# A change to a kernel

A Trainium2 kernel in Tile for eight cores. Each change is traced through the code before it is run; then its result is given, and at the end why.

## The inputs

From the reference program:

~~~python
D_MODEL = 1024
BATCH = 1
SEQ = 256
DEPTH = 2
GRID_W = 64
CTX_LEN = 256
HEAD_DIM = 64
N_HEADS_A = 8
N_KV_A = 2
N_HEADS_B = 8
N_KV_B = 2
G_A = N_HEADS_A // N_KV_A
G_B = N_HEADS_B // N_KV_B
QA = N_HEADS_A * HEAD_DIM
KVA = N_KV_A * HEAD_DIM
QB = N_HEADS_B * HEAD_DIM
KVB = N_KV_B * HEAD_DIM
IN_PROJ_WIDTH = QA + 2 * KVA + QB + 2 * KVB
IN_SPLITS = (QA, QA + KVA, QA + 2 * KVA, QA + 2 * KVA + QB, QA + 2 * KVA + QB + KVB)
MIX_OUT_WIDTH = QA + QB
WINDOW = 128
Q_BLOCK = 128
ROPE_THETA = 10000.0
ATTN_SCALE = HEAD_DIM ** -0.5
CONV_WIDTH = 3
D_FF = 2816
N_EXPERTS = 8
TOP_K = 2
D_FF_EXPERT = 3584
N_ADA = 6
EPS = 1e-6
N_ATTN_LAYERS = (DEPTH + 1) // 2
N_CONV_LAYERS = DEPTH // 2
kernel_name = 'hybrid_dit_gqa_window_shortconv_moe'
_drawn_inputs = setup_float32
def setup_float32(seed: int = 0) -> dict:
    key = jax.random.key(0)
    ks = jax.random.split(key, 25)
    f32 = jnp.float32
    D = D_MODEL
    NE, NO = N_ATTN_LAYERS, N_CONV_LAYERS
    def nrm(k, shape, scale):
        return jax.random.normal(k, shape, f32) * scale
    return {
        'x': nrm(ks[0], (BATCH, SEQ, D), 1.0),
        'c': nrm(ks[1], (BATCH, D), 1.0),
        'ctx': nrm(ks[2], (BATCH, CTX_LEN, D), 1.0),
        'c_ctx': nrm(ks[3], (D,), 1.0),
        'ada_w': nrm(ks[4], (DEPTH, D, N_ADA * D), 0.5 * D ** -0.5),
        'ada_b': nrm(ks[5], (DEPTH, N_ADA * D), 0.01),
        'norm1_g': 1.0 + nrm(ks[6], (DEPTH, D), 0.05),
        'norm2_g': 1.0 + nrm(ks[7], (DEPTH, D), 0.05),
        'attn_w_in': nrm(ks[8], (NE, D, IN_PROJ_WIDTH), D ** -0.5),
        'attn_w_out': nrm(ks[9], (NE, MIX_OUT_WIDTH, D), MIX_OUT_WIDTH ** -0.5),
        'qnorm_a': 1.0 + nrm(ks[10], (NE, HEAD_DIM), 0.05),
        'knorm_a': 1.0 + nrm(ks[11], (NE, HEAD_DIM), 0.05),
        'qnorm_b': 1.0 + nrm(ks[12], (NE, HEAD_DIM), 0.05),
        'knorm_b': 1.0 + nrm(ks[13], (NE, HEAD_DIM), 0.05),
        'sink_b': nrm(ks[14], (NE, N_HEADS_B), 0.5),
        'ffn_w_gate': nrm(ks[15], (NE, D, D_FF), D ** -0.5),
        'ffn_w_up': nrm(ks[16], (NE, D, D_FF), D ** -0.5),
        'ffn_w_down': nrm(ks[17], (NE, D_FF, D), D_FF ** -0.5),
        'conv_w_in': nrm(ks[18], (NO, D, 3 * D), D ** -0.5),
        'conv_w': nrm(ks[19], (NO, CONV_WIDTH, D), CONV_WIDTH ** -0.5),
        'conv_w_out': nrm(ks[20], (NO, D, D), D ** -0.5),
        'router_w': nrm(ks[21], (NO, D, N_EXPERTS), D ** -0.5),
        'moe_w_gate': nrm(ks[22], (NO, N_EXPERTS, D, D_FF_EXPERT), D ** -0.5),
        'moe_w_up': nrm(ks[23], (NO, N_EXPERTS, D, D_FF_EXPERT), D ** -0.5),
        'moe_w_down': nrm(ks[24], (NO, N_EXPERTS, D_FF_EXPERT, D), D_FF_EXPERT ** -0.5),
    }
def setup_float32(seed=0):
    import zlib
    import numpy as np
    out = dict(_drawn_inputs(seed))
    spreads = {}
    factors = {'qnorm_a': 8.0, 'knorm_a': 8.0, 'qnorm_b': 8.0, 'knorm_b': 8.0, 'sink_b': 8.0}
    for name, (base, spread) in spreads.items():
        noise = np.random.default_rng([zlib.crc32(name.encode()), seed]).standard_normal(out[name].shape)
        drawn = base * np.exp(spread * noise) if base else spread * noise
        out[name] = jnp.asarray(drawn.astype(out[name].dtype))
    for name, factor in factors.items():
        out[name] = (out[name] * factor).astype(out[name].dtype)
    return out
def setup_inputs():
    return {k: jnp.asarray(v).astype(jnp.bfloat16) for k, v in setup_float32(0).items()}
~~~

## The kernel

This version passes the check below. Parts that the changes do not touch are left out, as marked.

~~~python
import numpy as np
from concourse import mybir
import concourse.bass as bass
S8 = ("core_a", "core_b", "hbm")
BF = mybir.dt.bfloat16
F32 = mybir.dt.float32
I32 = mybir.dt.int32
ACTF = mybir.ActivationFunctionType
OP = mybir.AluOpType
AX = mybir.AxisListType
G8 = [list(range(8))]
EPS = 1e-6
NEG = -1.0e30
FT = [(0, 128), (128, 128), (256, 96)]
def input_shard_spec():
    return {
        "c": (None, S8),
        "c_ctx": (S8,),
        "ada_w": (None, S8, None),
        "attn_w_out": (None, None, S8),
        "ffn_w_gate": (None, None, S8),
        "ffn_w_up": (None, None, S8),
# ... lines 23 to 31 left out
    half = 32
# ... lines 33 to 47 left out
def const_bf():
    import ml_dtypes
    i = np.arange(128)
    ident = np.eye(128, dtype=np.float32)
    tri = (i[:, None] < i[None, :]).astype(np.float32)
    bd = (i[:, None] // 64 == i[None, :] // 64).astype(np.float32)
    return np.concatenate([ident, tri, bd], axis=1).astype(ml_dtypes.bfloat16)
def const_masks():
    import ml_dtypes
    i = np.arange(128)
    le = np.where(i[None, :] <= i[:, None], 0.0, NEG)
    ge = np.where(i[None, :] >= i[:, None], 0.0, NEG)
    b = np.concatenate([le, ge], axis=1)
    return np.concatenate([np.zeros_like(b), b], axis=0).astype(ml_dtypes.bfloat16)
def const_flags():
    f = np.zeros((2, 128, 4), np.float32)
    f[0, :, 0] = 1.0
    f[0, :, 2] = NEG
    f[1, :, 1] = 1.0
    return f.reshape(256, 4)
def kernel(tc, ins, outs):
    nc = tc.nc
    V, S, P, T, Y = nc.vector, nc.scalar, nc.gpsimd, nc.tensor, nc.sync
    out = outs[0]
    def gather(dst, src, pattern="R p f -> S p R f", kind="repeat"):
        with tc.collective(replica_groups=G8, shared_outs=[dst], sems=1) as cc:
            (recv,) = cc.sems
            inc = cc.remote_dma_broadcast_einops(dst, src, remote_sem=recv, **{kind: pattern})
            cc.wait_inc(recv, inc, acquire=[dst])
    def after(inst, gate):
        tc.add_manual_dep(inst.ins, gate.ins.name, mybir.DependencyInfo(mybir.DependencyClass.Sync, mybir.DependencyReason.DATA), reason="phase")
    def load(out, in_, gate=None, eng=Y):
        i = eng.dma_start(out=out, in_=in_)
        if gate is not None:
            after(i, gate)
        return i
# ... lines 84 to 87 left out
    with tc.sbuf_pool(name="big", bufs=1) as bigp, tc.sbuf_pool(name="sb", bufs=1) as pool, tc.psum_pool(name="ps", bufs=7) as pp, tc.psum_pool(name="pw", bufs=1) as pw, tc.manual_schedule(engines={mybir.EngineType.PE, mybir.EngineType.Activation, mybir.EngineType.DVE, mybir.EngineType.SP}):
        def big(shape, dt, name, kb):
            return bigp.tile(shape, dt, name=name, offset=int(kb * 1024))
        def rcv(shape=(128, 8, 256), dt=BF, name="rcv"):
            small = shape[2] < 64
            return pool.tile(list(shape), dt, name=name, tag="rcs" if small else "rcv", bufs=2)
        def snd():
            return pool.tile([128, 8, 256], BF, name="snd", tag="snd", bufs=2)
        def sb(shape, dt, name, **kw):
            return pool.tile(shape, dt, name=name, **kw)
        def bank(dt=F32):
            return pp.tile([128, 512 if dt == F32 else 1024], dt, name="bank", tag="bank")
        wgv = ins["moe_w_gate"][0, 0].rearrange("(k p) f -> p k f", p=128)
        wuv = ins["moe_w_up"][0, 0].rearrange("(k p) f -> p k f", p=128)
        wdv = ins["moe_w_down"][0, 0].rearrange("(f p) d -> p f d", p=128)
        SLOTS = [0, 1, 2, 3, 4, 13, 14, 15, 16, 17, 12, 11, 8, 9, 10, 5, 6, 7, 0, 1, 2]
        chunks = []
        halves = [0]
        def stream(n, gate=None):
            for _ in range(n):
                g, sub = divmod(halves[0], 6)
                half, kind = divmod(sub, 3)
                i = 3 * g + kind
                halves[0] += 1
                if not half:
                    chunks.append(big([128, 4, 1024] if kind == 2 else [128, 8, 512], BF, "wch%d" % i, 8 * SLOTS[i]))
                w = chunks[i]
                if kind == 2:
                    load(w[:, 2 * half:2 * half + 2], wdv[:, 4 * g + 2 * half:4 * g + 2 * half + 2, :], gate)
                else:
                    o = g * 512 + half * 256
                    load(w[:, :, half * 256:half * 256 + 256], (wgv, wuv)[kind][:, :, o:o + 256], gate)
        c2 = sb([128, 2], BF, "c2")
        ada = [big([128, 6144], BF, "ada0", 64), big([128, 6144], BF, "ada1", 76)]
        cbf = sb([128, 384], BF, "cbf")
        xx = big([128, 4, 1024], BF, "xx", 88)
        vecs = sb([128, 128], BF, "vecs")
        win = big([128, 8, 320], BF, "win", 112)
        w3 = ins["attn_w_in"][0].rearrange("(k p) n -> p k n", p=128)
        pv = V.partition_id()
# ... lines 128 to 142 left out
        ident, tri, bdiag = [cbf[:, i * 128:(i + 1) * 128] for i in range(3)]
        zer = sb([128, 512], BF, "zer")
        P.memset(zer[:], 0.0)
        epsc = sb([128, 1], F32, "epsc")
        P.memset(epsc[:], EPS)
        ones = sb([128, 128], BF, "ones")
        P.memset(ones[:], 1.0)
        onesf = sb([128, 128], F32, "onesf")
        P.memset(onesf[:], 1.0)
        mhalf = sb([128, 2], F32, "mhalf")
        P.memset(mhalf[:], -0.5)
        iota1 = sb([128, 256], F32, "iota1")
        P.iota(iota1[:], pattern=[[1, 256]], base=1, channel_multiplier=0, allow_small_or_imprecise_dtypes=True)
        wb = pw.tile([128, 512], F32, name="wb")
        def warm(n):
            for _ in range(n):
                T.matmul(wb[:, 128:512], zer[:, 0:128], zer[:, 0:384], start=True, stop=True)
        V.tensor_scalar(ec[:], ec[:], 1.0, None, op0=OP.add)
        V.reciprocal(ec[:], ec[:])
# ... lines 162 to 173 left out
        identf = sb([128, 128], F32, "identf")
# ... lines 175 to 213 left out
        def stats(h):
            sl = slice(2 * h, 2 * h + 2)
            S.activation(junk[:, 0], xx[:, 2 * h, :], ACTF.Square, accum_out=ssx[:, 2 * h:2 * h + 1])
            V.scalar_tensor_tensor(junk[:, 1], xx[:, 2 * h + 1, :], 1.0, xx[:, 2 * h + 1, :], op0=OP.mult, op1=OP.mult, accum_out=ssx[:, 2 * h + 1:2 * h + 2])
            S.activation(rs[:, sl], ssx[:, sl], ACTF.Ln, scale=1.0 / 1024, bias=epsc[:])
            S.activation(rs[:, sl], rs[:, sl], ACTF.Exp, scale=-0.5)
        def diags(h):
            sl = slice(2 * h, 2 * h + 2)
            V.tensor_copy(rsh[:, sl], rs[:, sl])
            V.tensor_tensor(rsl[:, sl], rs[:, sl], rsh[:, sl], op=OP.subtract)
            for t in (2 * h, 2 * h + 1):
                V.tensor_scalar(dgx[:, t, 0], ident, rs[:, t:t + 1], None, op0=OP.mult)
                V.tensor_scalar(dgx[:, t, 1], ident, rsl[:, t:t + 1], None, op0=OP.mult)
        def transp(h):
            tps = [bank() for _ in range(4)]
            for k in range(8):
                for t in range(2):
                    o = (k % 2) * 256 + t * 128
                    for e in range(2):
                        T.matmul(tps[k // 2][:, o:o + 128], xx[:, 2 * h + t, k * 128:(k + 1) * 128], dgx[:, 2 * h + t, e], start=(e == 0), stop=(e == 1))
            return tps
        def modulate(h, tps):
            j = 1 - h
            for k in range(8):
                src = tps[k // 2][:, (k % 2) * 256:(k % 2) * 256 + 256]
                dst = hT[:, k, 256 * h:256 * h + 256]
                if k % 2:
                    S.activation(dst, src, ACTF.Identity, scale=A0[:, k, j:j + 1], bias=m0[:, k, j:j + 1])
                else:
                    V.tensor_scalar(dst, src, A0[:, k, j:j + 1], m0[:, k, j:j + 1], op0=OP.mult, op1=OP.add)
# ... lines 244 to 333 left out
        for g in range(16, 48):
            T.matmul(wb[:, g - 16:g + 24], ada[0][:, g * 128:(g + 1) * 128], sc2p[:], start=True, stop=True)
        gb = V.tensor_copy(e1bs[:], wb[:, 0:32])
        e1br = rcv((128, 8, 32), F32, name="e1br")
        gather(e1br[:], e1bs[:])
        wgu = big([128, 8, 704], BF, "wgu", 40)
        load(wgu[:, :, 0:352], ins["ffn_w_gate"][0].rearrange("(k p) n -> p k n", p=128), gb)
        load(wgu[:, :, 352:704], ins["ffn_w_up"][0].rearrange("(k p) n -> p k n", p=128), gb)
        stream(1, gb)
        mx = sb([128, 4], F32, "mx")
        pr = big([128, 4, 512], BF, "pr", 136)
        skb = big([128, 4, 64], F32, "skb", 131)
        rd = big([128, 256], F32, "rd", 132)
        pT = big([128, 4, 4, 128], BF, "pT", 100)
        sps = []
        for qt in range(2):
            two = [bank(), bank()]
            sps.extend(two)
            kt = 3 - qt
            for h in range(2):
                hp = slice(64 * h, 64 * h + 64)
                T.matmul(two[h][:], qT[hp, qt * 128:(qt + 1) * 128], kT[hp, :], start=True, stop=False)
            for h in range(2):
                T.matmul(two[h][:, kt * 128:(kt + 1) * 128], ident, msk[:, qt], start=False, stop=True)
        tpp = [bank(BF), bank(BF)]
        po, pd = bank(), bank()
        skd = sb([128, 4], F32, "skd")
        def u_max(u):
            c = slice(u, u + 1)
            V.reduce_max(mx[:, c], sps[u][:], axis=AX.X)
            V.scalar_tensor_tensor(mx[:, c], mx[:, c], -0.125, s8[:, u % 2:u % 2 + 1], op0=OP.mult, op1=OP.min)
        def u_exp(u):
            S.activation(pr[:, u], sps[u][:], ACTF.Exp, scale=0.125, bias=mx[:, u:u + 1])
        def q_sink(qt):
            sl = slice(2 * qt, 2 * qt + 2)
            S.activation(skd[:, sl], skd[:, sl], ACTF.Exp)
            P.tensor_copy(skb[:, sl], skd[:, sl].unsqueeze(2).to_broadcast([128, 2, 64]))
        def q_sub(qt):
            sl = slice(2 * qt, 2 * qt + 2)
            V.tensor_tensor(skd[:, sl], mx[:, sl], s8[:], op=OP.subtract)
        def u_tr(u):
            for kt in range(4):
                o = (u // 2) * 512 + kt * 128
                T.transpose(tpp[u % 2][:, o:o + 128], pr[:, u, kt * 128:(kt + 1) * 128], ident)
        def u_ev(u, copy, lo=0, hi=512):
            o = (u // 2) * 512
            copy(pT[:, u].rearrange("p k q -> p (k q)")[:, lo:hi], tpp[u % 2][:, o + lo:o + hi])
        def q_den0(qt):
            for h in range(2):
                T.matmul(pd[64 * h:64 * h + 64, qt * 128:qt * 128 + 128], skb[:, 2 * qt + h], identf[:], start=True, stop=False)
        def q_den(qt):
            for kt in range(4):
                for h in range(2):
                    T.matmul(pd[64 * h:64 * h + 64, qt * 128:qt * 128 + 128], ones[:, 0:64], pT[:, 2 * qt + h, kt, :], start=False, stop=(kt == 3))
        def q_pv(qt):
            for kt in range(4):
                for h in range(2):
                    T.matmul(po[64 * h:64 * h + 64, qt * 128:qt * 128 + 128], vv[:, kt, :], pT[:, 2 * qt + h, kt, :], start=(kt == 0), stop=(kt == 3))
        def q_rec(qt):
            qs = slice(qt * 128, qt * 128 + 128)
            S.activation(rd[:, qs], pd[:, qs], ACTF.Ln)
            S.activation(rd[:, qs], rd[:, qs], ACTF.Exp, scale=-1.0)
        e1cs = sb([128, 48], F32, "e1cs")
        def e1c(lo, hi):
            for g in range(lo, hi):
                T.matmul(wb[:, g:g + 40], ada[1][:, g * 128:(g + 1) * 128], sc2p[:], start=True, stop=True)
        e1c(0, 24)
        u_max(0)
# ... lines 402 to 407 left out
        u_max(2)
        u_tr(1)
        q_sink(0)
        u_exp(2)
        u_max(3)
        u_tr(2)
        u_exp(3)
        q_sub(1)
        u_ev(0, V.tensor_copy)
        q_sink(1)
        u_ev(1, V.tensor_copy)
        u_ev(2, V.tensor_copy)
        u_tr(3)
        q_den0(0)
        q_den(0)
        q_pv(0)
        q_rec(0)
        u_ev(3, V.tensor_copy)
        q_den0(1)
        q_den(1)
        q_pv(1)
        q_rec(1)
        warm(4)
        S.preload_act_table_set("silu_and_others")
        V.tensor_copy(e1cs[:], wb[:, 0:48])
        e2s = pool.tile([128, 256], BF, name="e2s", tag="h1")
        mods = sb([128, 80], F32, "mods")
        m3 = mods[:].rearrange("p (j k) -> p j k", k=8)
        own = sb([128, 10], F32, "own")
        V.tensor_reduce(mods[:, 0:32], e1br[:].rearrange("p r c -> p c r"), axis=AX.X, op=OP.add)
        V.tensor_tensor(mods[:, 0:32], mods[:, 0:32], vT[:, 16:48], op=OP.add)
        Bf = sb([128, 8, 32], BF, "Bf")
        P.memset(Bf[:], 0.0)
        V.tensor_copy(Bf[:, :, 0], m3[:, 1, :])
        for qt in range(2):
            qs = slice(qt * 128, qt * 128 + 128)
            ge2 = V.tensor_tensor(e2s[:, qs], po[:, qs], rd[:, qs], op=OP.mult)
        e2r = rcv(name="e2r")
        e1cr = rcv((128, 8, 48), F32, name="e1cr")
        with tc.collective(replica_groups=G8, shared_outs=[e2r[:], e1cr[:]], sems=2) as cc:
            inc = [cc.remote_dma_broadcast_einops(d, x, remote_sem=cc.sems[i], repeat="R p f -> S p R f") for i, (d, x) in enumerate(((e2r[:], e2s[:]), (e1cr[:], e1cs[:])))]
            cc.wait_inc(cc.sems[0], inc[0], acquire=[e2r[:]])
            cc.wait_inc(cc.sems[1], inc[1], acquire=[e1cr[:]])
        wdn = big([128, 3, 1024], BF, "wdn", 51)
        load(wdn[:, 0:2, :], ins["ffn_w_down"][0, 0:256, :].rearrange("(k p) n -> p k n", p=128), ge2)
        load(wdn[0:96, 2, :], ins["ffn_w_down"][0, 256:352, :], ge2)
        V.tensor_copy(own[:, 0:4].unsqueeze(2), m3[:, 0:4, bass.ds(pv, 1)])
        vown = sb([128, 4], F32, "vown")
        V.tensor_copy(vown[:].unsqueeze(2), vT[:, 96:128].rearrange("p (j k) -> p j k", k=8)[:, :, bass.ds(pv, 1)])
        Afo = sb([128, 1], F32, "Afo")
        V.scalar_tensor_tensor(Afo[:], own[:, 2:3], 1.0, vown[:, 2:3], op0=OP.add, op1=OP.mult)
        xoT = sb([128, 256], BF, "xoT")
        xown = pool.tile([128, 2, 128], BF, name="xown", tag="h2")
        V.tensor_copy(xown[:], xx[:, 2:4, bass.ds(pv * 128, 128)])
        warm(3)
        tp = bank(BF)
        for t in range(2):
            T.transpose(tp[:, t * 128:(t + 1) * 128], xown[:, t, :], ident)
        V.tensor_copy(xoT[:], tp[:, 0:256])
        T.transpose(tpg[:, 136:139], cw3[:], ident[0:3, 0:3])
        cw = sb([128, 3], F32, "cw")
        V.tensor_copy(cw[:], tpg[:, 136:139])
# ... lines 470 to 481 left out
        def residual(pm, gain, base, scale, name):
# ... lines 483 to 486 left out
            sqx = pool.tile([128, 256], BF, name="sqx", tag="sqx", bufs=2)
# ... lines 488 to 503 left out
        def rstd_bcast(er):
            ms = pool.tile([128, 2], F32, name="ms", tag="ms", bufs=2)
            rgate[0] = V.tensor_reduce(ms[:], er[:].rearrange("p r c -> p c r"), axis=AX.X, op=OP.add)
            V.tensor_scalar(ms[:], ms[:], 1.0 / 1024, EPS, op0=OP.mult, op1=OP.add)
            P.tensor_tensor(ms[:], ms[:], mhalf[:], op=OP.pow)
            dg = pool.tile([128, 2, 128], F32, name="dg", tag="dg")
            V.tensor_tensor(dg[:], identf[:].unsqueeze(1).to_broadcast([128, 2, 128]), ms[:].unsqueeze(2).to_broadcast([128, 2, 128]), op=OP.mult)
            pb = bank()
            T.matmul(pb[:, 0:256], onesf[:], dg[:].rearrange("p t q -> p (t q)"), start=True, stop=True)
            r = pool.tile([128, 256], F32, name="rb", tag="rb")
            S.copy(r[:], pb[:, 0:256])
            return r
        pm = bank()
        for r in range(8):
            T.matmul(pm[:, 0:256], wo[:, r, :], e2r[:, r, :], start=(r == 0), stop=(r == 7))
        x1T, e3r, s3r, ge3 = residual(pm, own[:, 0:1], xoT, Afo[:], "1")
        wci = big([128, 8, 384], BF, "wci", 57)
        w4 = ins["conv_w_in"][0].rearrange("(k p) n -> p k n", p=128)
        for i in range(3):
            load(wci[:, :, i * 128:(i + 1) * 128], w4[:, :, bass.ds(pid * 128 + i * 1024, 128)], ge3)
        wco = sb([128, 8, 128], BF, "wco")
        load(wco[:], ins["conv_w_out"][0].rearrange("(k p) n -> p k n", p=128), ge3)
        stream(3, ge3)
        V.tensor_reduce(mods[:, 32:80], e1cr[:].rearrange("p r c -> p c r"), axis=AX.X, op=OP.add)
        V.tensor_tensor(mods[:, 32:80], mods[:, 32:80], vT[:, 48:96], op=OP.add)
        V.tensor_copy(own[:, 4:10].unsqueeze(2), m3[:, 4:10, bass.ds(pv, 1)])
        Aco = sb([128, 2], F32, "Aco")
        V.scalar_tensor_tensor(Aco[:, 0:1], own[:, 5:6], 1.0, vown[:, 1:2], op0=OP.add, op1=OP.mult)
        V.scalar_tensor_tensor(Aco[:, 1:2], own[:, 8:9], 1.0, vown[:, 3:4], op0=OP.add, op1=OP.mult)
        Bc = sb([128, 8, 32], BF, "Bc")
        P.memset(Bc[:], 0.0)
        V.tensor_copy(Bc[:, :, 0], m3[:, 4, :])
        Am = sb([128, 8], F32, "Am")
        V.scalar_tensor_tensor(Am[:], m3[:, 8, :], 1.0, vT[:, 120:128], op0=OP.add, op1=OP.mult)
# ... lines 538 to 543 left out
        e7s = sb([128, 154], F32, "e7s")
# ... lines 545 to 555 left out
        for i, (o, n) in enumerate(FT):
            gu = pool.tile([128, 2, 256], F32, name="gu", tag="gu", bufs=2)
            V.tensor_tensor(gu[0:n], fps[i][0:n, :].rearrange("p (j q) -> p j q", j=2), r1[0:n].unsqueeze(1).to_broadcast([n, 2, 256]), op=OP.mult)
            sg = pool.tile([128, 256], F32, name="sg", tag="sg", bufs=2)
# ... lines 560 to 597 left out
        gu1 = pool.tile([128, 2, 256], F32, name="gu1", tag="gu", bufs=2)
        gu2 = pool.tile([128, 2, 256], F32, name="gu2", tag="gu", bufs=2)
        tcg, tu, tb = gu1[:, 0], gu1[:, 1], gu2[:, 0]
        z = pool.tile([128, 256], BF, name="z", tag="h2")
        V.tensor_tensor(tcg, cps[1][:, 0:256], r2[:], op=OP.mult)
        S.activation(tcg, tcg, ACTF.Identity, bias=bc3[:, 1:2])
# ... lines 604 to 611 left out
        e6s = pool.tile([128, 256], BF, name="e6s", tag="h1")
# ... lines 613 to 622 left out
        x3T = pool.tile([128, 256], F32, name="x3T", tag="x1")
# ... lines 624 to 626 left out
        x3q = pool.tile([128, 256], BF, name="x3q", tag="sqx", bufs=2)
        S.activation(x3q[:], x3T[:], ACTF.Square)
        warm(3)
        tp = bank(BF)
        for t in range(2):
            T.transpose(tp[:, t * 128:(t + 1) * 128], x3b[:, t * 128:(t + 1) * 128], ident)
        S.copy(e7s[:, 0:128].bitcast(BF), tp[:, 0:256])
        pl = bank()
        for t in range(2):
            T.matmul(pl[:, 8 * t:8 * t + 8], x3T[:, t * 128:(t + 1) * 128], rwA[:], start=True, stop=True)
            T.matmul(pl[:, 16 + t:17 + t], x3q[:, t * 128:(t + 1) * 128], ones[:, 0:1], start=True, stop=True)
        ge7 = V.tensor_copy(e7s[:, 128:146], pl[:, 0:18])
        e7r = rcv((128, 8, 154), F32, name="e7r")
        gather(e7r[:], e7s[:])
        stream(36 - halves[0], ge7)
        warm(11)
        dgg = pool.tile([128, 2, 128], F32, name="dgg", tag="dg")
        V.tensor_scalar(dgg[:, 0], identf[:], own[:, 9:10], None, op0=OP.mult)
        pg = bank()
        T.matmul(pg[:, 0:128], onesf[:], dgg[:, 0], start=True, stop=True)
        warm(16)
        g2r = sb([128, 128], F32, "g2r")
        V.tensor_copy(g2r[:], pg[:, 0:128])
        L = sb([128, 26], F32, "L")
        V.tensor_reduce(L[:], e7r[:, :, 128:154].rearrange("p r c -> p c r"), axis=AX.X, op=OP.add)
        r3 = sb([128, 2], F32, "r3")
        V.tensor_scalar(r3[:], L[:, 16:18], 1.0 / 1024, EPS, op0=OP.mult, op1=OP.add)
        P.tensor_tensor(r3[:], r3[:], mhalf[:, 0:2], op=OP.pow)
        lg = sb([128, 2, 8], F32, "lg")
        top = sb([128, 2, 8], F32, "top")
        for t in range(2):
            V.scalar_tensor_tensor(lg[:, t], L[:, 8 * t:8 * t + 8], r3[:, t:t + 1], L[:, 18:26], op0=OP.mult, op1=OP.add)
        for t in range(2):
            V.max(top[:, t], lg[:, t])
        le = sb([128, 2], F32, "le")
        V.tensor_copy(le[:].unsqueeze(2), lg[:, :, bass.ds(pv, 1)])
        sel = sb([128, 2], BF, "sel")
        V.tensor_tensor(sel[:], le[:], top[:, :, 1], op=OP.is_ge)
        gt = sb([128, 2], F32, "gt")
        V.tensor_tensor(gt[:], top[:, :, 0], top[:, :, 1], op=OP.add)
        V.scalar_tensor_tensor(gt[:], gt[:], -0.5, le[:], op0=OP.mult, op1=OP.add)
        S.activation(gt[:], gt[:], ACTF.Tanh)
        pos = bank()
        T.matmul(pos[:, 0:1], tri, sel[:, 0:1], start=True, stop=True)
        T.matmul(pos[:, 1:2], tri, sel[:, 1:2], start=True, stop=False)
        T.matmul(pos[:, 1:2], ones[:], sel[:, 0:1], start=False, stop=True)
        T.matmul(pos[:, 2:3], ones[:], sel[:, 0:1], start=True, stop=False)
        T.matmul(pos[:, 2:3], ones[:], sel[:, 1:2], start=False, stop=True)
        warm(5)
        ps1 = sb([128, 2], F32, "ps1")
        V.scalar_tensor_tensor(ps1[:], pos[:, 0:2], 1.0, sel[:], op0=OP.add, op1=OP.mult)
        NS = 256
        Pr = sb([128, 2, NS], BF, "Pr")
        Pg = sb([128, 2, NS], BF, "Pg")
        for t in range(2):
            V.tensor_scalar(Pr[:, t], iota1[:, 0:NS], ps1[:, t:t + 1], r3[:, t:t + 1], op0=OP.is_equal, op1=OP.mult)
        cnt = sb([128, 2], I32, "cnt")
        cntf = sb([128, 2], F32, "cntf")
        V.tensor_scalar(cntf[:, 0:1], pos[:, 2:3], 128.5, 511.0, op0=OP.is_ge, op1=OP.mult)
        V.tensor_scalar(cnt[:, 0:1], pos[:, 2:3], 1.0, None, op0=OP.max)
        V.tensor_scalar(cnt[:, 1:2], cntf[:, 0:1], 1.0, None, op0=OP.add)
        V.tensor_scalar(gt[:], gt[:], 0.5, 0.5, op0=OP.mult, op1=OP.add)
        ptp = bank(BF)
        gath = []
        hg = pool.tile([128, 8, 256], BF, name="hg", tag="hg")
        for kp in range(4):
            ps = bank()
            gath.append(ps)
            for kk in range(2):
                k = 2 * kp + kk
                for t in range(2):
                    T.matmul(ps[:, kk * 256:kk * 256 + NS], e7r[:, k, t * 64:(t + 1) * 64].bitcast(BF), Pr[:, t], start=(t == 0), stop=(t == 1))
            for kk in range(2):
                k = 2 * kp + kk
                if kk:
                    V.tensor_scalar(hg[:, k], ps[:, kk * 256:kk * 256 + NS], Am[:, k:k + 1], m3[:, 7, k:k + 1], op0=OP.mult, op1=OP.add)
                else:
                    S.activation(hg[:, k], ps[:, kk * 256:kk * 256 + NS], ACTF.Identity, scale=Am[:, k:k + 1], bias=m3[:, 7, k:k + 1])
        for t in range(2):
            V.tensor_scalar(Pg[:, t], iota1[:, 0:NS], ps1[:, t:t + 1], gt[:, t:t + 1], op0=OP.is_equal, op1=OP.mult)
        gub = gath[0:3]
        py = [gath[3]] + [bank() for _ in range(3)]
        nv_t = T.value_load(cnt[0:1, 0:1], min_val=1, max_val=256)
        nw_t = T.value_load(cnt[0:1, 1:2], min_val=1, max_val=512)
        sreg, wreg = T.shape_register(0), T.shape_register(1)
        T.move_shape([sreg], [[(1, nv_t)]])
        T.move_shape([wreg], [[(1, nw_t)]])
        ysb = pool.tile([128, 2, 1024], BF, name="ysb", tag="snd", bufs=2)
        P.memset(ysb[:, 1, :], 0.0)
        for b in py[2:4]:
            T.matmul(b[:], zer[0:1, 0:128], zer[0:1, :], start=True, stop=False)
        ats = {}
        def gate_up(n):
            g, f = divmod(n, 4)
            wg, wu = chunks[3 * g:3 * g + 2]
            ps = gub[n % 3]
            for j, w in enumerate((wg, wu)):
                for k in range(8):
                    T.matmul(ps[:, 256 * j:256 * j + 256].shape_from_register(sreg), w[:, k, f * 128:(f + 1) * 128], hg[:, k, 0:256].shape_from_register(sreg), start=(k == 0), stop=(k == 7))
            sg = pool.tile([128, NS], F32, name="sgm", tag="sg", bufs=2)
            S.activation(sg[:], ps[:, 0:NS], ACTF.Silu)
            at = pool.tile([128, NS], BF, name="atm", tag="atm", bufs=3)
            V.tensor_tensor(at[:], ps[:, 256:256 + NS], sg[:], op=OP.mult)
            ats[n] = at
        def down(n):
            g, f = divmod(n, 4)
            wd, at = chunks[3 * g + 2], ats.pop(n)
            for hh in range(2):
                T.matmul(py[hh][:], at[:, 0:128], wd[:, f, hh * 512:(hh + 1) * 512], start=(n == 0), stop=(n == 27))
            for hh in range(2):
                T.matmul(py[2 + hh][:].shape_from_register(wreg), at[:, 128:256], wd[:, f, hh * 512:(hh + 1) * 512].shape_from_register(wreg), start=False, stop=(n == 27))
        for n in range(30):
            if n < 28:
                gate_up(n)
            if n >= 2:
                down(n - 2)
            if n == 1:
                PgT = pool.tile([128, 2, 256], BF, name="PgT", tag="rb")
                tp = ptp
                for s in range(2):
                    for t in range(2):
                        T.transpose(tp[:, s * 256 + t * 128:s * 256 + t * 128 + 128], Pg[:, t, s * 128:(s + 1) * 128], ident)
                V.tensor_copy(PgT[:].rearrange("p s q -> p (s q)"), tp[:, 0:512])
            if n == 2:
                nw_v = V.value_load(cnt[0:1, 1:2], min_val=1, max_val=512)
                vreg = V.shape_register(0)
                V.move_shape([vreg], [[(1, nw_v)]])
            if n == 5:
                stream(6)
            if 22 <= n < 27:
                warm(3)
        S.copy(ysb[:, 0, 0:512], py[0][:])
        V.tensor_copy(ysb[:, 0, 512:1024], py[1][:])
        for hh in range(2):
            V.tensor_copy(ysb[:, 1, hh * 512:hh * 512 + 512].shape_from_register(vreg), py[2 + hh][:].shape_from_register(vreg))
        e8a = pool.tile([128, 2, 8, 128], BF, name="e8a", tag="snd", bufs=2)
        e9a = pool.tile([128, 2, 8, 128], BF, name="e9a", tag="hg")
        e8r = pool.tile([128, 2, 8, 128], BF, name="e8r", tag="rcv", bufs=2)
        x4 = pool.tile([128, 2, 128], F32, name="x4", tag="dg")
        e9s = sb([128, 2, 128], BF, "e9s")
        for t in range(2):
            for hh in range(2):
                ps = bank()
                T.matmul(ps[:], PgT[:, 0, t * 128:(t + 1) * 128], ysb[:, 0, hh * 512:(hh + 1) * 512], start=True, stop=False)
                T.matmul(ps[:].shape_from_register(wreg), PgT[:, 1, t * 128:(t + 1) * 128], ysb[:, 1, hh * 512:(hh + 1) * 512].shape_from_register(wreg), start=False, stop=True)
                (V.tensor_copy if hh else S.copy)(e8a[:, t, 4 * hh:4 * hh + 4, :], ps[:].rearrange("p (j d) -> p j d", j=4))
        with tc.collective(replica_groups=G8, shared_outs=[e8r[:, 0], e8r[:, 1]], sems=2) as cc:
            inc = [cc.remote_dma_broadcast_einops(e8r[:, t], e8a[:, t], remote_sem=cc.sems[t], rearrange="R p S f -> S p R f") for t in range(2)]
            for t in range(2):
                cc.wait_inc(cc.sems[t], inc[t], acquire=[e8r[:, t]])
        warm(8)
        for t in range(2):
            pm = bank()
            for r in range(8):
                T.matmul(pm[:, 0:128], ident, e8r[:, t, r, :], start=(r == 0), stop=(r == 7))
# ... lines 782 to 790 left out
~~~

## The check

Each version is built for the chip and then run in the instruction-level simulator with its race detector on. The run must end, and the outputs must be finite and agree with the reference within bounds. A version can fail by a data race, a semaphore race, a deadlock, NaN or inf, wrong values, a read of memory that it has not written, or a refusal by the build. The simulator fills memory that was never written with NaN and refuses most reads of bytes that still belong to an earlier tile. Tile gives a tile its slot at its first write; tiles of one tag take their slots in the order in which the code first writes them, while other ready work may be reordered; a deadlock over slots is found when the kernel is built.

## Change 1, to the kernel above

~~~diff
--- before.py
+++ after.py
@@ -101,19 +101,21 @@
         wuv = ins["moe_w_up"][0, 0].rearrange("(k p) f -> p k f", p=128)
         wdv = ins["moe_w_down"][0, 0].rearrange("(f p) d -> p f d", p=128)
         SLOTS = [0, 1, 2, 3, 4, 13, 14, 15, 16, 17, 12, 11, 8, 9, 10, 5, 6, 7, 0, 1, 2]
-        chunks = []
+        chunks = {}
         halves = [0]
         def stream(n, gate=None):
             for _ in range(n):
                 g, sub = divmod(halves[0], 6)
-                half, kind = divmod(sub, 3)
+                half, kind = divmod(sub, 3) if g < 6 else ((0, 0), (0, 1), (1, 0), (1, 1), (0, 2), (1, 2))[sub]
                 i = 3 * g + kind
                 halves[0] += 1
                 if not half:
-                    chunks.append(big([128, 4, 1024] if kind == 2 else [128, 8, 512], BF, "wch%d" % i, 8 * SLOTS[i]))
+                    chunks[i] = big([128, 4, 1024] if kind == 2 else [128, 8, 512], BF, "wch%d" % i, 8 * SLOTS[i])
                 w = chunks[i]
                 if kind == 2:
-                    load(w[:, 2 * half:2 * half + 2], wdv[:, 4 * g + 2 * half:4 * g + 2 * half + 2, :], gate)
+                    step = 1 if halves[0] == 42 else 2
+                    for f in range(2 * half, 2 * half + 2, step):
+                        load(w[:, f:f + step], wdv[:, 4 * g + f:4 * g + f + step, :], gate)
                 else:
                     o = g * 512 + half * 256
                     load(w[:, :, half * 256:half * 256 + 256], (wgv, wuv)[kind][:, :, o:o + 256], gate)
@@ -151,7 +153,7 @@
         P.memset(onesf[:], 1.0)
         mhalf = sb([128, 2], F32, "mhalf")
         P.memset(mhalf[:], -0.5)
-        iota1 = sb([128, 256], F32, "iota1")
+        iota1 = sb([128, 256], BF, "iota1")
         P.iota(iota1[:], pattern=[[1, 256]], base=1, channel_multiplier=0, allow_small_or_imprecise_dtypes=True)
         wb = pw.tile([128, 512], F32, name="wb")
         def warm(n):
@@ -339,7 +341,7 @@
         wgu = big([128, 8, 704], BF, "wgu", 40)
         load(wgu[:, :, 0:352], ins["ffn_w_gate"][0].rearrange("(k p) n -> p k n", p=128), gb)
         load(wgu[:, :, 352:704], ins["ffn_w_up"][0].rearrange("(k p) n -> p k n", p=128), gb)
-        stream(1, gb)
+        stream(2, gb)
         mx = sb([128, 4], F32, "mx")
         pr = big([128, 4, 512], BF, "pr", 136)
         skb = big([128, 4, 64], F32, "skb", 131)
@@ -355,8 +357,7 @@
                 T.matmul(two[h][:], qT[hp, qt * 128:(qt + 1) * 128], kT[hp, :], start=True, stop=False)
             for h in range(2):
                 T.matmul(two[h][:, kt * 128:(kt + 1) * 128], ident, msk[:, qt], start=False, stop=True)
-        tpp = [bank(BF), bank(BF)]
-        po, pd = bank(), bank()
+        tpp = [bank(BF) for _ in range(3)]
         skd = sb([128, 4], F32, "skd")
         def u_max(u):
             c = slice(u, u + 1)
@@ -373,25 +374,25 @@
             V.tensor_tensor(skd[:, sl], mx[:, sl], s8[:], op=OP.subtract)
         def u_tr(u):
             for kt in range(4):
-                o = (u // 2) * 512 + kt * 128
-                T.transpose(tpp[u % 2][:, o:o + 128], pr[:, u, kt * 128:(kt + 1) * 128], ident)
+                o = (u == 1) * 512 + kt * 128
+                T.transpose(tpp[max(u - 1, 0)][:, o:o + 128], pr[:, u, kt * 128:(kt + 1) * 128], ident)
         def u_ev(u, copy, lo=0, hi=512):
-            o = (u // 2) * 512
-            copy(pT[:, u].rearrange("p k q -> p (k q)")[:, lo:hi], tpp[u % 2][:, o + lo:o + hi])
+            o = (u == 1) * 512
+            copy(pT[:, u].rearrange("p k q -> p (k q)")[:, lo:hi], tpp[max(u - 1, 0)][:, o + lo:o + hi])
         def q_den0(qt):
             for h in range(2):
-                T.matmul(pd[64 * h:64 * h + 64, qt * 128:qt * 128 + 128], skb[:, 2 * qt + h], identf[:], start=True, stop=False)
+                T.matmul(pd[qt][64 * h:64 * h + 64, 0:128], skb[:, 2 * qt + h], identf[:], start=True, stop=False)
         def q_den(qt):
             for kt in range(4):
                 for h in range(2):
-                    T.matmul(pd[64 * h:64 * h + 64, qt * 128:qt * 128 + 128], ones[:, 0:64], pT[:, 2 * qt + h, kt, :], start=False, stop=(kt == 3))
+                    T.matmul(pd[qt][64 * h:64 * h + 64, 0:128], ones[:, 0:64], pT[:, 2 * qt + h, kt, :], start=False, stop=(kt == 3))
         def q_pv(qt):
             for kt in range(4):
                 for h in range(2):
                     T.matmul(po[64 * h:64 * h + 64, qt * 128:qt * 128 + 128], vv[:, kt, :], pT[:, 2 * qt + h, kt, :], start=(kt == 0), stop=(kt == 3))
         def q_rec(qt):
             qs = slice(qt * 128, qt * 128 + 128)
-            S.activation(rd[:, qs], pd[:, qs], ACTF.Ln)
+            S.activation(rd[:, qs], pd[qt][:, 0:128], ACTF.Ln)
             S.activation(rd[:, qs], rd[:, qs], ACTF.Exp, scale=-1.0)
         e1cs = sb([128, 48], F32, "e1cs")
         def e1c(lo, hi):
@@ -412,30 +413,32 @@
         u_max(3)
         u_tr(2)
         u_exp(3)
+        u_ev(0, V.tensor_copy)
         q_sub(1)
-        u_ev(0, V.tensor_copy)
+        u_ev(1, V.tensor_copy)
+        po, pd = bank(), [bank(), bank()]
+        q_den0(0)
+        u_tr(3)
         q_sink(1)
-        u_ev(1, V.tensor_copy)
         u_ev(2, V.tensor_copy)
-        u_tr(3)
-        q_den0(0)
         q_den(0)
         q_pv(0)
+        u_ev(3, V.tensor_copy)
         q_rec(0)
-        u_ev(3, V.tensor_copy)
         q_den0(1)
         q_den(1)
         q_pv(1)
         q_rec(1)
-        warm(4)
         S.preload_act_table_set("silu_and_others")
-        V.tensor_copy(e1cs[:], wb[:, 0:48])
         e2s = pool.tile([128, 256], BF, name="e2s", tag="h1")
         mods = sb([128, 80], F32, "mods")
         m3 = mods[:].rearrange("p (j k) -> p j k", k=8)
         own = sb([128, 10], F32, "own")
         V.tensor_reduce(mods[:, 0:32], e1br[:].rearrange("p r c -> p c r"), axis=AX.X, op=OP.add)
+        V.tensor_copy(e1cs[:], wb[:, 0:48])
         V.tensor_tensor(mods[:, 0:32], mods[:, 0:32], vT[:, 16:48], op=OP.add)
+        xown = pool.tile([128, 2, 128], BF, name="xown", tag="h2")
+        V.tensor_copy(xown[:], xx[:, 2:4, bass.ds(pv * 128, 128)])
         Bf = sb([128, 8, 32], BF, "Bf")
         P.memset(Bf[:], 0.0)
         V.tensor_copy(Bf[:, :, 0], m3[:, 1, :])
@@ -457,9 +460,7 @@
         Afo = sb([128, 1], F32, "Afo")
         V.scalar_tensor_tensor(Afo[:], own[:, 2:3], 1.0, vown[:, 2:3], op0=OP.add, op1=OP.mult)
         xoT = sb([128, 256], BF, "xoT")
-        xown = pool.tile([128, 2, 128], BF, name="xown", tag="h2")
-        V.tensor_copy(xown[:], xx[:, 2:4, bass.ds(pv * 128, 128)])
-        warm(3)
+        warm(2)
         tp = bank(BF)
         for t in range(2):
             T.transpose(tp[:, t * 128:(t + 1) * 128], xown[:, t, :], ident)
@@ -523,7 +524,7 @@
             load(wci[:, :, i * 128:(i + 1) * 128], w4[:, :, bass.ds(pid * 128 + i * 1024, 128)], ge3)
         wco = sb([128, 8, 128], BF, "wco")
         load(wco[:], ins["conv_w_out"][0].rearrange("(k p) n -> p k n", p=128), ge3)
-        stream(3, ge3)
+        stream(4, ge3)
         V.tensor_reduce(mods[:, 32:80], e1cr[:].rearrange("p r c -> p c r"), axis=AX.X, op=OP.add)
         V.tensor_tensor(mods[:, 32:80], mods[:, 32:80], vT[:, 48:96], op=OP.add)
         V.tensor_copy(own[:, 4:10].unsqueeze(2), m3[:, 4:10, bass.ds(pv, 1)])
@@ -635,7 +636,8 @@
         for t in range(2):
             T.matmul(pl[:, 8 * t:8 * t + 8], x3T[:, t * 128:(t + 1) * 128], rwA[:], start=True, stop=True)
             T.matmul(pl[:, 16 + t:17 + t], x3q[:, t * 128:(t + 1) * 128], ones[:, 0:1], start=True, stop=True)
-        ge7 = V.tensor_copy(e7s[:, 128:146], pl[:, 0:18])
+        V.tensor_copy(e7s[:, 128:144], pl[:, 0:16])
+        ge7 = V.tensor_scalar(e7s[:, 144:146], pl[:, 16:18], 1.0 / 1024, EPS / 8, op0=OP.mult, op1=OP.add)
         e7r = rcv((128, 8, 154), F32, name="e7r")
         gather(e7r[:], e7s[:])
         stream(36 - halves[0], ge7)
@@ -644,49 +646,53 @@
         V.tensor_scalar(dgg[:, 0], identf[:], own[:, 9:10], None, op0=OP.mult)
         pg = bank()
         T.matmul(pg[:, 0:128], onesf[:], dgg[:, 0], start=True, stop=True)
-        warm(16)
+        warm(9)
         g2r = sb([128, 128], F32, "g2r")
         V.tensor_copy(g2r[:], pg[:, 0:128])
         L = sb([128, 26], F32, "L")
+        r3 = sb([128, 2], F32, "r3")
+        V.tensor_reduce(r3[:], e7r[:, :, 144:146].rearrange("p r c -> p c r"), axis=AX.X, op=OP.add)
+        P.tensor_tensor(r3[:], r3[:], mhalf[:, 0:2], op=OP.pow)
         V.tensor_reduce(L[:], e7r[:, :, 128:154].rearrange("p r c -> p c r"), axis=AX.X, op=OP.add)
-        r3 = sb([128, 2], F32, "r3")
-        V.tensor_scalar(r3[:], L[:, 16:18], 1.0 / 1024, EPS, op0=OP.mult, op1=OP.add)
-        P.tensor_tensor(r3[:], r3[:], mhalf[:, 0:2], op=OP.pow)
         lg = sb([128, 2, 8], F32, "lg")
         top = sb([128, 2, 8], F32, "top")
         for t in range(2):
             V.scalar_tensor_tensor(lg[:, t], L[:, 8 * t:8 * t + 8], r3[:, t:t + 1], L[:, 18:26], op0=OP.mult, op1=OP.add)
-        for t in range(2):
-            V.max(top[:, t], lg[:, t])
         le = sb([128, 2], F32, "le")
         V.tensor_copy(le[:].unsqueeze(2), lg[:, :, bass.ds(pv, 1)])
+        for t in range(2):
+            V.max(top[:, t], lg[:, t])
         sel = sb([128, 2], BF, "sel")
         V.tensor_tensor(sel[:], le[:], top[:, :, 1], op=OP.is_ge)
         gt = sb([128, 2], F32, "gt")
         V.tensor_tensor(gt[:], top[:, :, 0], top[:, :, 1], op=OP.add)
         V.scalar_tensor_tensor(gt[:], gt[:], -0.5, le[:], op0=OP.mult, op1=OP.add)
         S.activation(gt[:], gt[:], ACTF.Tanh)
+        pyx = [bank() for _ in range(3)]
+        for b in pyx[1:]:
+            T.matmul(b[:], zer[0:1, 0:128], zer[0:1, :], start=True, stop=False)
         pos = bank()
         T.matmul(pos[:, 0:1], tri, sel[:, 0:1], start=True, stop=True)
         T.matmul(pos[:, 1:2], tri, sel[:, 1:2], start=True, stop=False)
         T.matmul(pos[:, 1:2], ones[:], sel[:, 0:1], start=False, stop=True)
         T.matmul(pos[:, 2:3], ones[:], sel[:, 0:1], start=True, stop=False)
         T.matmul(pos[:, 2:3], ones[:], sel[:, 1:2], start=False, stop=True)
-        warm(5)
         ps1 = sb([128, 2], F32, "ps1")
+        cnt = sb([128, 2], I32, "cnt")
+        cntf = sb([128, 2], F32, "cntf")
         V.scalar_tensor_tensor(ps1[:], pos[:, 0:2], 1.0, sel[:], op0=OP.add, op1=OP.mult)
+        V.tensor_scalar(cnt[:, 0:1], pos[:, 2:3], 1.0, None, op0=OP.max)
         NS = 256
         Pr = sb([128, 2, NS], BF, "Pr")
         Pg = sb([128, 2, NS], BF, "Pg")
         for t in range(2):
             V.tensor_scalar(Pr[:, t], iota1[:, 0:NS], ps1[:, t:t + 1], r3[:, t:t + 1], op0=OP.is_equal, op1=OP.mult)
-        cnt = sb([128, 2], I32, "cnt")
-        cntf = sb([128, 2], F32, "cntf")
-        V.tensor_scalar(cntf[:, 0:1], pos[:, 2:3], 128.5, 511.0, op0=OP.is_ge, op1=OP.mult)
-        V.tensor_scalar(cnt[:, 0:1], pos[:, 2:3], 1.0, None, op0=OP.max)
-        V.tensor_scalar(cnt[:, 1:2], cntf[:, 0:1], 1.0, None, op0=OP.add)
-        V.tensor_scalar(gt[:], gt[:], 0.5, 0.5, op0=OP.mult, op1=OP.add)
-        ptp = bank(BF)
+        def count_reg(eng, col, idx, top):
+            v = nc.values_load(cnt[0:1, col:col + 1], engines=(eng.engine,), min_val=1, max_val=top, skip_runtime_bounds_check_because="made by max or add from a count of 256 tokens")
+            reg = eng.shape_register(idx)
+            eng.move_shape([reg], [[(1, v)]])
+            return reg
+        sreg, areg, vreg0 = count_reg(T, 0, 0, 256), count_reg(S, 0, 0, 256), count_reg(V, 0, 0, 256)
         gath = []
         hg = pool.tile([128, 8, 256], BF, name="hg", tag="hg")
         for kp in range(4):
@@ -695,81 +701,79 @@
             for kk in range(2):
                 k = 2 * kp + kk
                 for t in range(2):
-                    T.matmul(ps[:, kk * 256:kk * 256 + NS], e7r[:, k, t * 64:(t + 1) * 64].bitcast(BF), Pr[:, t], start=(t == 0), stop=(t == 1))
+                    T.matmul(ps[:, kk * 256:kk * 256 + NS].shape_from_register(sreg), e7r[:, k, t * 64:(t + 1) * 64].bitcast(BF), Pr[:, t].shape_from_register(sreg), start=(t == 0), stop=(t == 1))
             for kk in range(2):
                 k = 2 * kp + kk
                 if kk:
-                    V.tensor_scalar(hg[:, k], ps[:, kk * 256:kk * 256 + NS], Am[:, k:k + 1], m3[:, 7, k:k + 1], op0=OP.mult, op1=OP.add)
+                    V.tensor_scalar(hg[:, k].shape_from_register(vreg0), ps[:, kk * 256:kk * 256 + NS].shape_from_register(vreg0), Am[:, k:k + 1], m3[:, 7, k:k + 1], op0=OP.mult, op1=OP.add)
                 else:
-                    S.activation(hg[:, k], ps[:, kk * 256:kk * 256 + NS], ACTF.Identity, scale=Am[:, k:k + 1], bias=m3[:, 7, k:k + 1])
+                    S.activation(hg[:, k].shape_from_register(areg), ps[:, kk * 256:kk * 256 + NS].shape_from_register(areg), ACTF.Identity, scale=Am[:, k:k + 1], bias=m3[:, 7, k:k + 1])
+        V.tensor_scalar(cntf[:, 0:1], pos[:, 2:3], 128.5, 511.0, op0=OP.is_ge, op1=OP.mult)
+        V.tensor_scalar(cnt[:, 1:2], cntf[:, 0:1], 1.0, None, op0=OP.add)
+        V.tensor_scalar(gt[:], gt[:], 0.5, 0.5, op0=OP.mult, op1=OP.add)
         for t in range(2):
             V.tensor_scalar(Pg[:, t], iota1[:, 0:NS], ps1[:, t:t + 1], gt[:, t:t + 1], op0=OP.is_equal, op1=OP.mult)
         gub = gath[0:3]
-        py = [gath[3]] + [bank() for _ in range(3)]
-        nv_t = T.value_load(cnt[0:1, 0:1], min_val=1, max_val=256)
-        nw_t = T.value_load(cnt[0:1, 1:2], min_val=1, max_val=512)
-        sreg, wreg = T.shape_register(0), T.shape_register(1)
-        T.move_shape([sreg], [[(1, nv_t)]])
-        T.move_shape([wreg], [[(1, nw_t)]])
+        py = [gath[3]] + pyx
+        wreg = None
         ysb = pool.tile([128, 2, 1024], BF, name="ysb", tag="snd", bufs=2)
         P.memset(ysb[:, 1, :], 0.0)
-        for b in py[2:4]:
-            T.matmul(b[:], zer[0:1, 0:128], zer[0:1, :], start=True, stop=False)
         ats = {}
         def gate_up(n):
             g, f = divmod(n, 4)
-            wg, wu = chunks[3 * g:3 * g + 2]
+            wg, wu = chunks[3 * g], chunks[3 * g + 1]
             ps = gub[n % 3]
             for j, w in enumerate((wg, wu)):
                 for k in range(8):
                     T.matmul(ps[:, 256 * j:256 * j + 256].shape_from_register(sreg), w[:, k, f * 128:(f + 1) * 128], hg[:, k, 0:256].shape_from_register(sreg), start=(k == 0), stop=(k == 7))
             sg = pool.tile([128, NS], F32, name="sgm", tag="sg", bufs=2)
             S.activation(sg[:], ps[:, 0:NS], ACTF.Silu)
-            at = pool.tile([128, NS], BF, name="atm", tag="atm", bufs=3)
+            at = pool.tile([128, NS], BF, name="atm", tag="atm", bufs=4)
             V.tensor_tensor(at[:], ps[:, 256:256 + NS], sg[:], op=OP.mult)
             ats[n] = at
-        def down(n):
+        def down(n, hhs=(0, 1)):
             g, f = divmod(n, 4)
-            wd, at = chunks[3 * g + 2], ats.pop(n)
-            for hh in range(2):
+            wd, at = chunks[3 * g + 2], ats[n]
+            for hh in hhs:
                 T.matmul(py[hh][:], at[:, 0:128], wd[:, f, hh * 512:(hh + 1) * 512], start=(n == 0), stop=(n == 27))
-            for hh in range(2):
                 T.matmul(py[2 + hh][:].shape_from_register(wreg), at[:, 128:256], wd[:, f, hh * 512:(hh + 1) * 512].shape_from_register(wreg), start=False, stop=(n == 27))
-        for n in range(30):
-            if n < 28:
-                gate_up(n)
-            if n >= 2:
-                down(n - 2)
+        for n in range(28):
+            if n >= 22:
+                warm(2)
+            gate_up(n)
             if n == 1:
+                wreg = count_reg(T, 1, 1, 512)
                 PgT = pool.tile([128, 2, 256], BF, name="PgT", tag="rb")
-                tp = ptp
+                tp = wb[:].bitcast(BF)
                 for s in range(2):
                     for t in range(2):
                         T.transpose(tp[:, s * 256 + t * 128:s * 256 + t * 128 + 128], Pg[:, t, s * 128:(s + 1) * 128], ident)
                 V.tensor_copy(PgT[:].rearrange("p s q -> p (s q)"), tp[:, 0:512])
             if n == 2:
-                nw_v = V.value_load(cnt[0:1, 1:2], min_val=1, max_val=512)
-                vreg = V.shape_register(0)
-                V.move_shape([vreg], [[(1, nw_v)]])
+                vreg = count_reg(V, 1, 0, 512)
+            if 2 <= n < 26:
+                down(n - 2)
             if n == 5:
                 stream(6)
-            if 22 <= n < 27:
-                warm(3)
-        S.copy(ysb[:, 0, 0:512], py[0][:])
-        V.tensor_copy(ysb[:, 0, 512:1024], py[1][:])
-        for hh in range(2):
-            V.tensor_copy(ysb[:, 1, hh * 512:hh * 512 + 512].shape_from_register(vreg), py[2 + hh][:].shape_from_register(vreg))
+        warm(2)
+        for n in (24, 25, 26):
+            down(n)
         e8a = pool.tile([128, 2, 8, 128], BF, name="e8a", tag="snd", bufs=2)
         e9a = pool.tile([128, 2, 8, 128], BF, name="e9a", tag="hg")
         e8r = pool.tile([128, 2, 8, 128], BF, name="e8r", tag="rcv", bufs=2)
         x4 = pool.tile([128, 2, 128], F32, name="x4", tag="dg")
         e9s = sb([128, 2, 128], BF, "e9s")
-        for t in range(2):
-            for hh in range(2):
+        for hh in range(2):
+            down(27, (hh,))
+        for hh in range(2):
+            cs = slice(hh * 512, hh * 512 + 512)
+            (V.tensor_copy if hh else S.copy)(ysb[:, 0, cs], py[hh][:])
+            V.tensor_copy(ysb[:, 1, cs].shape_from_register(vreg), py[2 + hh][:].shape_from_register(vreg))
+            for t in range(2):
                 ps = bank()
-                T.matmul(ps[:], PgT[:, 0, t * 128:(t + 1) * 128], ysb[:, 0, hh * 512:(hh + 1) * 512], start=True, stop=False)
-                T.matmul(ps[:].shape_from_register(wreg), PgT[:, 1, t * 128:(t + 1) * 128], ysb[:, 1, hh * 512:(hh + 1) * 512].shape_from_register(wreg), start=False, stop=True)
-                (V.tensor_copy if hh else S.copy)(e8a[:, t, 4 * hh:4 * hh + 4, :], ps[:].rearrange("p (j d) -> p j d", j=4))
+                T.matmul(ps[:], PgT[:, 0, t * 128:(t + 1) * 128], ysb[:, 0, cs], start=True, stop=False)
+                T.matmul(ps[:].shape_from_register(wreg), PgT[:, 1, t * 128:(t + 1) * 128], ysb[:, 1, cs].shape_from_register(wreg), start=False, stop=True)
+                (V.tensor_copy if t else S.copy)(e8a[:, t, 4 * hh:4 * hh + 4, :], ps[:].rearrange("p (j d) -> p j d", j=4))
         with tc.collective(replica_groups=G8, shared_outs=[e8r[:, 0], e8r[:, 1]], sems=2) as cc:
             inc = [cc.remote_dma_broadcast_einops(e8r[:, t], e8a[:, t], remote_sem=cc.sems[t], rearrange="R p S f -> S p R f") for t in range(2)]
             for t in range(2):
~~~

### Trace

1. The diff, in order.
- `stream`: `chunks` becomes a dict; group 6 takes another half order; the 42nd half is split into two loads.
- `iota1`: F32 to BF.
- `stream(1, gb)` becomes 2; `stream(3, ge3)` becomes 4.
- Attention: three `tpp` banks, `pd` split over two banks, `po`/`pd` created later, evacuations reordered.
- `warm(4)` removed; the `e1cs` copy and `xown` move; `warm(3)` becomes 2.
- `e7s[:, 144:146]` now carries scaled sums; `r3` is reduced from them.
- `pyx` banks are taken before `pos`, two of them zeroed; `ptp` gives way to `wb`.
- `count_reg` loads counts on PE, ACT and DVE; the gather and its evacuation into `hg` become register-shaped.
- Expert loop: `atm` bufs 4, later downs, `warm` moved, final block reordered by `hh`.

2. `stream`. For group 6 the subs give (half, kind) = (0,0), (0,1), (1,0), (1,1), (0,2), (1,2). Each kind meets half 0 first, so `chunks[18]`, `[19]`, `[20]` exist before their second half. At sub 5 `halves[0]` is 42 and `step = 1`: f = 2, then 3, slices `w[:, 2:3]` and `w[:, 3:4]`, source rows 26 and 27. All of chunk 20 is covered. `stream(36 - halves[0], ge7)` still stops at 36, and `stream(6)` adds the rest. Which half now lands earlier at `gb` time, and whether its bytes have an earlier owner, depends on omitted lines and is not guessed.

3. Reuse of slots 0 to 2. Chunks 18 to 20 need chunks 0 to 2 released. Chunk 2 is last read by `down(3)`, traced at n = 5 before `stream(6)`. Nothing in `down(3)` needs chunk 18, so there is no cycle.

4. `iota1` in bf16. Does 1..256 survive? Eight significand bits hold every integer through 256. `ps1` is at most 256 in fp32, so `is_equal` still matches exactly.

5. Attention banks (bufs=7). First writes: four `sps`, `tpp[0]` (u = 0, 1), `tpp[1]` (u = 2), `pd[0]` in `q_den0(0)`, `tpp[2]` in `u_tr(3)`, `po`, `pd[1]`. Even with one more live bank, `pd[0]`, `tpp[2]`, `po` and `pd[1]` need only `sps[0..3]`, whose last reads are `u_exp(0..3)`, all earlier on ACT. `u_exp(3)` needs `u_max(3)`, earlier on DVE. No loop closes.

6. Indices. u = 0 uses `tpp[0]` column 0, u = 1 `tpp[0]` column 512, u = 2 `tpp[1]`, u = 3 `tpp[2]`; `u_ev` uses the same formula. `pd[qt][64h:64h+64, 0:128]` takes its starting matmul per half; h = 0 and h = 1 are in different quadrants, so one start does not clear the other, by the Trainium skill's PSUM page on zero regions. `q_rec` reads `pd[qt][:, 0:128]`, fully written.

7. `e1cs` copy. `wb[:, 0:48]` is produced by `e1c`; `warm` writes only columns 128 to 511, and clearing bits leaves data alone. The copy still precedes the collective that sends `e1cs`. `xown` is now read from `xx` before `warm(2)`; `xx` is long written, and the transpose reads it afterwards.

8. `e7s`. Each core sends s/1024 + EPS/8; summed over eight this is total/1024 + EPS, the old value. `L[:, 16:18]` is no longer read. `lg` still reads 0:16 and 18:26. The Pool `pow` has SBUF operands.

9. Banks in the expert part. First writes are `pyx[1]`, `pyx[2]`, `pos`, `gath[0..3]`: seven. `pyx[0]` comes eighth, in `down(0)`, as `py[1]`, once `pos` is released by DVE's `cntf`. DVE reaches `cntf` after the gather evacuation, which needs only the gather matmuls. `py` = `gath[3]`, `pyx[0]`, `pyx[1]`, `pyx[2]`, so the zeroed ones are `py[2:4]`, as their `start=False` requires.

10. `wb` for `PgT`: four bf16 transposes fill bf16 columns 0 to 511, fp32 columns 0 to 255, all read by the following copy. Runs are even and aligned. The next `warm` is at n = 22.

11. `atm`: at n = 27 the live ones are 24, 25, 26, 27; the slot of 23 was freed by `down(23)` at n = 25. Four bufs suffice. `wreg` is set at n = 1, before `down(0)` at n = 2. `vreg` reuses DVE index 0 after the last `vreg0` use.

12. Register-shaped gather. `count_reg(T, 0, 0, 256)` gives nv, the number of tokens whose top two include this core's expert. With 256 tokens and two of eight experts the mean is 64. The matmuls write `ps[:, kk * 256:kk * 256 + NS].shape_from_register(sreg)`: columns 0..nv-1 and 256..256+nv-1. `hg` receives nv columns, and `gate_up` reads the same nv columns of `hg`; that pair agrees.

13. Who writes the rest of the `gath` banks? `gub = gath[0:3]`; `gate_up(0)` writes `ps[:, 256 * j:256 * j + 256].shape_from_register(sreg)`, again nv columns per half. Then `S.activation(sg[:], ps[:, 0:NS], ACTF.Silu)` reads all 256 columns, and `V.tensor_tensor(at[:], ps[:, 256:256 + NS], ...)` reads 256..511. With nv = 64 that leaves columns 64 to 255 and 320 to 511 read but written by nothing under this tile. Before the change the gather wrote `ps[:, kk * 256:kk * 256 + NS]` in full, both halves, so those columns held this tile's finite values. The change removes exactly that write.

14. Does anything else cover them? The `zer` matmuls fill only `pyx[1:]`, not `gath[0:3]`. No memset of those banks appears; all lines between their creation and n = 0 are printed. The banks were earlier `bank` tiles, so those bytes still belong to an earlier tile, and the simulator refuses such a read. Would it be harmless numerically? The stale slots meet zero rows of `PgT`, so finite leftovers would vanish; the refusal stands regardless. Only nv = 256 on every core escapes, which eight experts sharing 512 assignments cannot give. If a register-shaped write were credited with its whole static shape, the read would pass; the printed lines do not show that.

15. Final block: `down(27, (hh,))` finishes `py[hh]` and `py[2+hh]` before each is copied. `ysb[:, 1]` is memset, and the `PgT` matmuls read `wreg` columns. The four `ps` banks use the three freed `gub` banks and then `py[0]`/`py[2]`. `e8a[:, t, 4hh:4hh+4]` is fully written. This closes.

16. Weighing. No deadlock, race or arithmetic fault was found in the printed lines. The first fault expected is at `gate_up(0)`: the Silu reads columns nv..255 of `gath[0]`, which the shortened gather no longer writes. It occurs on every schedule for any core with nv < 256. The forecast is a refused read of another tile's bytes; the doubt is how register-shaped writes are credited.

Verdict before the run: it reads memory that it has not written, or goes out of bounds (chance of passing: 21 in 100).

### Result

The version read memory that it had not written, or went out of bounds.

~~~text
concourse.bass_interp.WorkerFailure: Worker process crashed during simulation: 1 (exit code 1), 2 (exit code 1), 3 (exit code 1), 4 (exit code 1), 5 (exit code 1), 6 (exit code 1), 7 (exit code 1), 8 (exit code 1)
Worker 1 raised RuntimeError: Attempt to read data for psum tensor bank_1274 (id: 53) accessed memory that's potentially conflicting with
- bank_1124 (line 99, id: 45)
(The other workers' errors are in this exception's `raised`, and on stderr.)
~~~

## Trying a fix

Steps 13 and 14 found this fault: `bank_1274` (id 53) is likely `gath[0]`, and `bank_1124` (line 99, id 45) the earlier owner of its unwritten columns. A repair can write `gath[0:3]` in full. Shortening the reads instead would leave `at` unwritten.

~~~diff
--- before.py
+++ after.py
@@ -699,4 +699,6 @@
             ps = bank()
             gath.append(ps)
+            if kp < 3:
+                T.matmul(ps[:], zer[:, 0:128], zer[:], start=True, stop=True)
             for kk in range(2):
                 k = 2 * kp + kk
~~~

Each of the three banks now gets 512 columns of zeros before its gather. Later starting matmuls clear bits, not data, so columns past the count stay zero, and Silu and the product give zeros there. `gath[3]` needs nothing: `down(0)` writes it whole. First-write order is unchanged and no tile is added. The remaining risk is a second fault hidden behind this one, in the register reloads or the omitted lines, which weighs little. Chance of passing: 85 in 100.

The patched version passed the check.

The pass confirms that three full-width zero writes are enough: with them, no other printed read was refused. It cures the fault, since the columns past the count now hold defined zeros; it was not run on a chip. The register-shaped gather stays. What it adds is one 512-column matmul per bank on PE, inside the gather loop.

## Why change 1 failed

The rule that decides the case comes from the check: the simulator refuses most reads of bytes that still belong to an earlier tile. The refused read shows further that a register-shaped write claims only the columns that the register counts. Before the change the full-width gather filled both halves of every bank.

On a chip the stale columns give columns of `at` past the count, and those give `py` rows past it. The matching columns of `Pg` are zero, because `ps1` never exceeds the count. Finite leftovers vanish, but leftovers that overflow or read as NaN would survive multiplication by zero. What the banks hold there is not settled.

The trace in hindsight. The forecast was right, and by the real cause: steps 12 to 14 decided it, and they hold.
The open doubt of step 14, whether a register-shaped write is credited with its full static shape, is settled: the read was refused, so it is not. Step 14 weighed the numerical harm for finite leftovers only. Steps 2 and 5 rested partly on left-out lines; the patched version passed with both parts unchanged.

To carry over. When a write is narrowed by a shape register, list every later read of the same tile that is wider than the count and find who writes the remaining columns.
